# A change to a kernel

A Trainium2 kernel in raw Bass. Each change is traced through the code before it is run; then its result is given, and at the end why.

## The inputs

From the reference program:

~~~python
D_MODEL = 1024
BATCH = 1
SEQ = 1024
DEPTH = 2
DEC_BATCH = 8
DEC_SEQ = 1
PAST_LEN = 1024
PAGE_SIZE = 128
MIX_W = D_MODEL
POOL_W = MIX_W // 2
POOL_WINDOWS = (2, 4, 8, 16)
POOL_GROUPS = len(POOL_WINDOWS)
POOL_GC = POOL_W // POOL_GROUPS
POOL_HIST = max(POOL_WINDOWS) - 1
ATTN_W = MIX_W - POOL_W
HEAD_DIM = 64
VDIM = 2 * HEAD_DIM
N_HEADS = ATTN_W // VDIM
IN_W = POOL_W + 3 * ATTN_W
D_FF = 2816
CONV_W = 3
ROPE_THETA = 10000.0
Q_BLOCK = 128
EPS = 1e-6
kernel_name = "hymba_pool_diffattn_convffn_step"
F32 = jnp.float32
_drawn_inputs = setup_inputs
def setup_inputs(seed: int = 0) -> dict:
    key = jax.random.key(seed)
    ks = jax.random.split(key, 24)
    n = lambda i, shape: jax.random.normal(ks[i], shape, F32)
    n_pages = PAST_LEN // PAGE_SIZE
    n_used = DEC_BATCH * n_pages
    n_pool = n_used + max(1, n_used // 4)
    page_table = jax.random.permutation(ks[0], n_pool)[:n_used].reshape(DEC_BATCH, n_pages).astype(jnp.int32)
    return {
        "x_prompt": n(1, (BATCH, SEQ, D_MODEL)),
        "x_sample": n(2, (DEC_BATCH, DEC_SEQ, D_MODEL)),
        "cache_k": n(3, (DEPTH, n_pool, PAGE_SIZE, N_HEADS, VDIM)),
        "cache_v": n(4, (DEPTH, n_pool, PAGE_SIZE, N_HEADS, VDIM)),
        "state_pool": n(5, (DEPTH, DEC_BATCH, POOL_HIST, POOL_W)),
        "state_conv": n(6, (DEPTH, DEC_BATCH, CONV_W - 1, D_FF)),
        "page_table": page_table,
        "norm1_g": 1.0 + 0.02 * n(7, (DEPTH, D_MODEL)),
        "w_in": n(8, (DEPTH, D_MODEL, IN_W)) * D_MODEL ** -0.5,
        "pool_w": n(9, (DEPTH, POOL_GROUPS, POOL_GC, POOL_GC)) * POOL_GC ** -0.5,
        "pool_scale": 1.0 + 0.1 * n(10, (DEPTH, POOL_W)),
        "lam_q1": 0.1 * n(11, (DEPTH, HEAD_DIM)),
        "lam_k1": 0.1 * n(12, (DEPTH, HEAD_DIM)),
        "lam_q2": 0.1 * n(13, (DEPTH, HEAD_DIM)),
        "lam_k2": 0.1 * n(14, (DEPTH, HEAD_DIM)),
        "subln_g": 1.0 + 0.02 * n(15, (DEPTH, VDIM)),
        "w_out": n(16, (DEPTH, MIX_W, D_MODEL)) * MIX_W ** -0.5,
        "norm2_g": 1.0 + 0.02 * n(17, (DEPTH, D_MODEL)),
        "w_up": n(18, (DEPTH, D_MODEL, 2 * D_FF)) * D_MODEL ** -0.5,
        "conv_w": n(19, (DEPTH, CONV_W, D_FF)) * CONV_W ** -0.5,
        "conv_b": 0.01 * n(20, (DEPTH, D_FF)),
        "w_down": n(21, (DEPTH, D_FF, D_MODEL)) * D_FF ** -0.5,
        "final_g": 1.0 + 0.02 * n(22, (D_MODEL,)),
    }
def setup_inputs(seed=0):
    import zlib
    import numpy as np
    out = dict(_drawn_inputs(seed))
    spreads = {}
    factors = {'subln_g': 4.849, 'conv_b': 21.941, 'final_g': 8.065, 'norm2_g': 2.806}
    for name, (base, spread) in spreads.items():
        noise = np.random.default_rng([zlib.crc32(name.encode()), seed]).standard_normal(out[name].shape)
        drawn = base * np.exp(spread * noise) if base else spread * noise
        out[name] = __import__('jax').numpy.asarray(drawn.astype(out[name].dtype))
    for name, factor in factors.items():
        out[name] = (out[name] * factor).astype(out[name].dtype)
    return out
~~~

## The kernel

This version passes the check below. Parts that the changes do not touch are left out, as marked.

~~~python
import math
from contextlib import ExitStack
import numpy as np
import concourse.bass as bass
from concourse import mybir
F32 = mybir.dt.float32
F32R = mybir.dt.float32r
I32 = mybir.dt.int32
BF16 = mybir.dt.bfloat16
ALU = mybir.AluOpType
ACT = mybir.ActivationFunctionType
AX_X = mybir.AxisListType.X
P = 128
# ... lines 14 to 20 left out
N_HEADS, HEAD_DIM = 4, 64
# ... lines 22 to 28 left out
TW = T // NT
KC = D_MODEL // P
FC = D_FF // P
QT_N = SEQ // P
# ... lines 33 to 36 left out
PAIRS = KC // 2
# ... lines 38 to 47 left out
U_O, U_Z, U_FFN = 16, 24, 25
U_LAYER = U_FFN + 3 * FC
CHUNKS, RAW_CHUNKS, CHUNK_AT = 6, 3, 18
R_LAYER = U_LAYER + RAW_CHUNKS
ORDER = [7, 0, 6, 1, 5, 2, 4, 3]
FILL = [30, 36, 24, 34, 22, 32, 18, 20]
FILL_OUT = [27, 60, 63, 74, 66, 74, 66, 54]
FILL_TAIL = 20
# ... lines 56 to 63 stand in the diff
def rounds(i):
    return [list(range(a, min(a + 4, i + 1))) for a in range(0, i + 1, 4)]
def third(s, counts):
    return 0 if counts is FILL_OUT and s == 0 else counts[s] // 3
# ... lines 68 to 77 left out
for _name, _width in (("ident", P), ("ones", P), ("causal", P), ("rowsel", 8), ("partsel", 16), ("sign", 2),
# ... lines 79 to 91 left out
def constants(n_pool):
    c = np.zeros((P, CON_W), np.float32)
    def put(name, value, rows=slice(None)):
        a, w = CON[name]
        c[rows, a:a + w] = np.asarray(value, np.float32).reshape(-1, w) if np.ndim(value) else value
    put("ident", np.eye(P))
    put("ones", 1.0)
    put("causal", np.where(np.arange(P)[None, :] > np.arange(P)[:, None], MASKED, 0.0))
# ... lines 100 to 108 left out
    put("poolinv", np.broadcast_to([[1.0 / w for w in POOL_WINDOWS]], (P, 4)))
    put("poolhead", np.broadcast_to([[1.0 / min(t + 1, w) for w in POOL_WINDOWS for t in range(16)]], (P, 64)))
    li = [0.8 - 0.6 * math.exp(-0.3 * n) for n in range(DEPTH)]
    put("idx_at", np.broadcast_to([np.arange(DEPTH * N_HEADS) * GROUPS * n_pool], (P, DEPTH * N_HEADS)))
    put("lam_init", np.broadcast_to([li], (P, DEPTH)))
    put("one_minus", np.broadcast_to([[1.0 - x for x in li]], (P, DEPTH)))
# ... lines 115 to 123 left out
def hybrid_decoder_kernel(nc, x_prompt, x_sample, cache_k, cache_v, state_pool, state_conv, page_table, w_in, pool_w,
# ... lines 125 to 127 left out
    with ExitStack() as ctx:
        SBUF_AT = [16512]
        def sb(name, shape, dt=F32):
            width = 2 if dt == BF16 else 4
            at = SBUF_AT[0]
            SBUF_AT[0] += -(-math.prod(shape[1:]) * width // 32) * 32
            return nc.alloc_sbuf_tensor_at(name, shape, dt, offset=at)
        def over(name, shape, at, dt=F32):
            return nc.alloc_sbuf_tensor_at(name, shape, dt, offset=at)
        def sem(name):
            return ctx.enter_context(nc.semaphore(name))
        resid = sb("resid", [P, KC, T])
        act_hi = sb("act_hi", [P, KC, T], F32R)
        act_lo = sb("act_lo", [P, KC, T], F32R)
        LO_END = SBUF_AT[0]
        w_raw = sb("w_raw", [P, SLOTS, T])
        w_hi = sb("w_hi", [P, SLOTS, 1024], F32R)
        w_lo = sb("w_lo", [P, SLOTS, 1024], F32R)
# ... lines 146 to 152 stand in the diff
        rsv = sb("rsv", [P, QT_N + 1])
        rb16 = sb("rb16", [P, 16])
        rows_out = sb("rows_out", [P, P])
        v_dup = sb("v_dup", [8, P])
        parts_b = sb("parts_b", [P, P])
        utail = sb("utail", [P, 4, 23])
        lam = sb("lam", [P, 16])
        pages = sb("pages", [P, DEC_BATCH], I32)
        idx = sb("idx", [P, DEPTH * N_HEADS, DEC_BATCH], I32)
        ARENA_AT = SBUF_AT[0]
        arena = sb("arena", [P, 15360])
        assert SBUF_AT[0] <= 229368, SBUF_AT[0]
        def area(at, width):
            return arena[:, at:at + width]
# ... lines 167 to 182 left out
        parts_a = con[:, CON["causal"][0]:CON["causal"][0] + P]
# ... lines 184 to 212 left out
        bank = ctx.enter_context(nc.psum_tensor("bank", [P, 8, 512], F32))
        table_in, rope_in, params_in, lam_in_s, pages_in = (sem("table_in"), sem("rope_in"), sem("params_in"),
                                                            sem("lam_landed"), sem("pages_in"))
        x_in = [sem(f"x_in{i}") for i in range(QT_N + 1)]
        raw_in = [sem(f"raw_landed{i}") for i in range(SLOTS)]
        page_in = [sem(f"page_landed{i}") for i in range(4)]
        pw_in, st_in, sc_in, rot_in = (sem("pool_w_landed"), sem("state_pool_landed"), sem("state_conv_landed"),
                                       sem("rotated_landed"))
        k_out_s, v_out_s, ks_out_s, vs_out_s, u_out_s = (sem("k_stored"), sem("v_stored"), sem("k_sample_stored"),
                                                         sem("v_sample_stored"), sem("u_stored"))
        conv_out_s, pool_copy, y_out = sem("conv_stored"), sem("pool_copied"), sem("y_stored")
        y_spilled, o_spilled = [sem(f"y{h}_spilled") for h in range(N_HEADS)], [sem("o0_spilled"), sem("o1_spilled")]
        bank_full = [sem(f"bank{b}_full") for b in range(8)]
        bank_free = [sem(f"bank{b}_free") for b in range(8)]
        fg_full, fg_free = [sem("ffn0_full"), sem("ffn1_full")], [sem("ffn0_free"), sem("ffn1_free")]
        w_hi_done, w_lo_done = sem("w_hi_done"), sem("w_lo_done")
        chunk_hi, chunk_lo = sem("chunk_hi_done"), sem("chunk_lo_done")
        values_part = sem("values_part")
        chunk_in = [sem(f"chunk{c}_landed") for c in range(RAW_CHUNKS, CHUNKS)]
        sq_done, sum_done, hi_done, lo_done = sem("sq_done"), sem("square_sums"), sem("act_hi_done"), sem("act_lo_done")
        norm_rs, norm_diag = sem("norm_rs"), sem("norm_diag")
# ... lines 234 to 239 stand in the diff
        soft_min_done, soft_diag_done = sem("soft_min_done"), sem("soft_diag_done")
        soft_exp, soft_sum_done = sem("soft_exp_done"), sem("soft_sum_done")
        diag8_done = sem("self_weights_done")
        idx_ready, par_ready = sem("idx_ready"), sem("par_ready")
        ext0_done, rows_kept = sem("first_ext_done"), sem("conv_rows_kept")
        ext_done, taps0, tap1, conv_done = sem("ext_done"), sem("tap2_done"), sem("tap1_done"), sem("conv_done")
        silu_done, scaled_done, g_hi_done, g_lo_done = (sem("silu_done"), sem("gate_scaled"), sem("gate_hi_done"),
                                                        sem("gate_lo_done"))
        dve_step, act_step, lam_sum, lam_exp = sem("dve_step"), sem("act_step"), sem("lam_sum"), sem("lam_exp")
        last_up, end_mul, end_hi, end_lo = sem("last_up"), sem("end_scaled"), sem("end_hi_done"), sem("end_lo_done")
        g_in, g_ready = sem("final_g_landed"), sem("final_g_ready")
        row_sum, row_eps, row_rms = sem("row_squares"), sem("row_eps"), sem("row_rms")
        def c_(name, rows=slice(None)):
            a, w = CON[name]
            return con[rows, a:a + w]
        def c_at(name, n, width=1):
            a, _ = CON[name]
            return con[:, a + n:a + n + width]
        def sl(n, width):
            return slice(n, n + width) if isinstance(n, int) else bass.ds(n, width)
        def p_at(name, layer, n, width=1):
            a, _ = PAR[name]
            return par[:, layer, sl(n + a, width)]
        ident, ones = c_("ident"), c_("ones")
        cos, sin = c_("cos"), c_("sin")
# ... lines 265 to 279 left out
        USES, USE = [0] * 8, {}
        def claim(pe, name, b):
            USE[name] = (b, USES[b])
            if USES[b]:
                pe.wait_ge(bank_free[b], USES[b])
            USES[b] += 1
            return b
# ... lines 287 to 289 left out
        def full(eng, name):
            b, n = USE[name]
            eng.wait_ge(bank_full[b], n + 1)
            return b
        def freed(eng, name):
            b, n = USE[name]
            eng.wait_ge(bank_free[b], n + 1)
        def flat(b):
            return bank[:, b:b + 2, :].rearrange("p a b -> p (a b)")
# ... lines 299 to 358 left out
        def _(pe):
# ... lines 360 to 449 left out
            def last_values(l, n, banks):
                lead = KC // 2
                first = [(NT - 2, k) for k in range(lead)]
                both = [(t, k + d) for k in range(KC - lead) for t, d in ((NT - 2, lead), (NT - 1, 0))]
# ... lines 454 to 466 left out
            def first_out(l, banks):
                to = {}
                unit_ready(l, U_O)
                for t, n in FIRST_OUT:
                    c = CHUNK_ORDER[n]
                    if n == 0:
                        to[t] = claim(pe, ("g", l, U_O, t), next(banks))
                    if t == 0:
                        pe.wait_ge(chunk_lo, l * (CHUNKS + 1) + n + 1)
                    for a, (w, x) in enumerate(((w_hi, act_hi), (w_lo, act_hi), (w_hi, act_lo))):
# ... lines 477 to 481 left out
            def out_slice(l, m, t, b):
                claim(pe, ("g", l, U_O + m, t), b)
                unit_ready(l, U_O + m)
                for c in range(KC - 1):
                    for a, (w, x) in enumerate(((w_hi, act_hi), (w_lo, act_hi), (w_hi, act_lo))):
# ... lines 487 to 504 left out
            def y_part(l, h, banks):
                for t in range(NT):
                    b = claim(pe, ("y", l, h, t), next(banks))
# ... lines 508 to 513 left out
            def turn_k(it, r, b):
                claim(pe, ("kt", it, r), b)
# ... lines 516 to 518 left out
                for a in range(4):
                    i = 4 * r + a
                    ins = pe.transpose(bank[:, b, a * P:(a + 1) * P], k[:, i * P:(i + 1) * P], ident)
                ins.then_inc(bank_full[b], 1)
            def small_k(it, b=6):
                claim(pe, ("ks", it), b)
                pe.transpose(bank[0:8, b, 0:P], k_buf[it % 2][:, SEQ:T], ident).then_inc(bank_full[b], 1)
            def small_q(it):
                b = claim(pe, ("qs", it), 6)
                pe.wait_ge(roped, it * 2 + 2)
                pe.transpose(bank[0:8, b, 0:P], q_buf[it % 2][:, SEQ:T], ident).then_inc(bank_full[b], 1)
            def scores(it, s):
                i = ORDER[s]
                q, k = q_buf[it % 2], k_buf[it % 2]
                for c in range(2):
                    claim(pe, ("s", it, s, c), 2 + 2 * c)
                if s == 0:
                    pe.wait_ge(roped, it * 2 + 2)
                halves = [(2 + 2 * c, slice(c * HEAD_DIM, (c + 1) * HEAD_DIM)) for c in range(2)]
                for n, at in enumerate(range(0, i * P, 512)):
                    w = min(512, i * P - at)
                    for b, rows in halves:
                        pe.matmul(bank[:, b + n, 0:w], q[rows, i * P:(i + 1) * P], k[rows, at:at + w],
# ... lines 542 to 550 stand in the diff
                if r == 0:
                    freed(pe, ("s", it, s, 1))
                for n, i in enumerate(rounds(ORDER[s])[r]):
                    ins = pe.transpose(bank[:, b, n * P:(n + 1) * P], probs[s % 2][:, i * P:(i + 1) * P], ident)
                ins.then_inc(bank_full[b], 1)
            def weigh(it, s):
                b = claim(pe, ("o", it, s), 7)
# ... lines 558 to 560 left out
                for r, blocks in enumerate(rounds(i)):
                    freed(pe, ("p", it, s, r))
                    for n, j in enumerate(blocks):
# ... lines 564 to 566 left out
            def turn_out(it, n, b=6):
                claim(pe, ("to", it, n), b)
                if n == QT_N:
                    freed(pe, ("so", it))
                    pe.transpose(bank[:, b, 0:8], o_norm8, ident[0:8, 0:8]).then_inc(bank_full[b], 1)
                else:
                    freed(pe, ("o", it, n))
                    pe.transpose(bank[:, b, 0:P], o_norm, ident).then_inc(bank_full[b], 1)
            def turn_v(it, r, b):
                claim(pe, ("vt", it, r), b)
# ... lines 577 to 579 left out
                for a in range(4):
                    i = 4 * r + a
                    ins = pe.transpose(bank[:, b, a * P:(a + 1) * P], v_T[:, i * P:(i + 1) * P], ident)
                ins.then_inc(bank_full[b], 1)
# ... lines 584 to 591 stand in the diff
                b = claim(pe, ("sl", it), 6)
                pe.wait_ge(qk_done, it + 1)
                pe.matmul(bank[:, b, 16:32], ones, comp8, start=True, stop=True)
                pe.wait_ge(soft_diag_done, it + 1)
                pe.matmul(bank[:, b, 0:16], ones[0:16, :], soft_diag, start=True, stop=True
                          ).then_inc(bank_full[b], 1)
            def spread_sums(it):
                b = claim(pe, ("sw", it), 7)
                pe.wait_ge(soft_sum_done, it + 1)
                pe.matmul(bank[:, b, 0:16], ones, soft_sum, start=True, stop=True).then_inc(bank_full[b], 1)
            def sample_values(it, half):
                b = claim(pe, ("sv", it, half), 6)
# ... lines 604 to 613 left out
            def sample_out(it, b):
                claim(pe, ("so", it), b)
                sel = c_("partsel")
# ... lines 617 to 622 left out
            def z_tile(l, i):
                for j in range(PAIRS):
                    b = claim(pe, ("z", l, i, j), (1, 4)[j % 2])
# ... lines 626 to 628 left out
                    for a in range(2):
                        m = 2 * j + a
                        for n_, (w, x) in enumerate(((w_hi, act_hi), (w_lo, act_hi), (w_hi, act_lo))):
# ... lines 632 to 634 left out
            for l in range(DEPTH):
# ... lines 636 to 639 left out
                def u_out(j, i):
# ... lines 641 to 643 left out
                    b = claim(pe, ("g", l, j, T_ORDER[i]), next(banks))
# ... lines 645 to 657 left out
                b = claim(pe, ("rsv", l), 6)
                for t in range(QT_N):
                    pe.matmul(bank[:, b, t:t + 1], rb[:, t * P:(t + 1) * P], ident[:, 0:1], start=True, stop=True)
                pe.matmul(bank[0:16, b, QT_N:QT_N + 1], rb16[:, :], ident[:, 0:1], start=True, stop=True
# ... lines 662 to 678 left out
                b = claim(pe, ("ut", l), 6)
                for h in range(N_HEADS):
                    ins = pe.transpose(bank[0:POOL_HIST, b, h * P:(h + 1) * P], utail[:, h, 0:POOL_HIST], ident)
                ins.then_inc(bank_full[b], 1)
                b = claim(pe, ("us", l), 0)
                for h in range(N_HEADS):
                    ins = pe.transpose(bank[0:8, b, h * P:(h + 1) * P], utail[:, h, POOL_HIST:POOL_HIST + 8], ident)
                ins.then_inc(bank_full[b], 1)
                banks = ring((0, 1))
                for h in range(N_HEADS):
                    it = l * N_HEADS + h
                    final = h == N_HEADS - 1
                    if final:
# ... lines 692 to 694 left out
                    else:
                        items = [("in", u(h + 1), t) for u in (U_K, U_Q, U_V) for t in range(NT)]
                        if h == N_HEADS - 2:
                            items[7:] = [("values", U_V(h + 1), 0)]
                        fill = slices(l, items, banks)
# ... lines 700 to 706 stand in the diff
                            scores(it, s + 1)
                        elif not final:
                            scores(it + 1, 0)
                        if final and s == 0:
# ... lines 711 to 715 left out
                            turn_out(it - 1, QT_N - 1, 7)
# ... lines 717 to 719 left out
                            turn_out(it - 1, QT_N, 3)
# ... lines 721 to 725 left out
                        if s == 7 and not final:
# ... lines 727 to 730 left out
                        def some(n):
                            nonlocal left
                            n = 0 if final else n
                            take(fill, n)
                            left -= n
                        take(fill, part)
# ... lines 737 to 744 stand in the diff
                            some(2 if h else 0)
                            turn_v(it, 0, 5)
                            turn_v(it, 1, 3)
                            some(2)
                            small_v(it)
                            if h:
                                some(2)
                                turn_out(it - 1, QT_N, 5)
                        if s == 4:
                            if final:
# ... lines 755 to 761 stand in the diff
                                turn_k(it + 1, 0, 6)
                            take(fill, left - 4)
                            left = 4
                            if not final:
                                turn_k(it + 1, 1, 7)
                            sample_values(it, 0)
                        if s == 7:
                            if not final:
                                small_k(it + 1, 7)
                                some(left - 2)
                            else:
                                take(fill, 8)
# ... lines 774 to 779 stand in the diff
                            sample_out(it, next(banks))
                        weigh(it, s)
                it = l * N_HEADS + N_HEADS - 1
                take(fill, FILL_TAIL)
                turn_out(it, QT_N)
                z_tile(l, 0)
                turn_out(it, QT_N - 1)
# ... lines 787 to 804 left out
                def up_unit(u, n, i=0, between=None):
                    unit_ready(l, n, i * 6)
                    wait_group(u)
                    for k in range(KC):
                        if between and k == 1:
                            between()
                        for n_, (w, x) in enumerate(((w_hi, act_hi), (w_lo, act_hi), (w_hi, act_lo))):
# ... lines 812 to 815 left out
                def turn_conv_state():
                    b = claim(pe, ("cst", l), 6)
                    pe.wait_ge(sc_in, (l + 1) * 16 * KC)
                    for g in range(NT):
                        rows = min(P, 16 * FC - g * P)
                        ins = pe.transpose(bank[:, b, g * P:g * P + rows], conv_raw[0:rows, g, :],
                                           ident[0:rows, 0:rows])
                    ins.then_inc(bank_full[b], 1)
                def turn_kept():
                    b = claim(pe, ("kept", l), 7)
                    pe.wait_ge(rows_kept, (l + 1) * FC)
                    columns = area(7616, 18 * FC)
                    for g in range(4):
                        n = min(P, 18 * FC - g * P)
                        ins = pe.transpose(bank[0:n, b, g * P:(g + 1) * P], columns[:, g * P:g * P + n], ident)
                    ins.then_inc(bank_full[b], 1)
                def down_part(u, n, m, hi, lo, begins, ends):
                    for n_, (w, x) in enumerate(((w_hi, hi), (w_hi, lo), (w_lo, hi))):
# ... lines 834 to 863 left out
                def end_pair(i, j):
# ... lines 865 to 869 left out
                    for n, hi, lo in ((U_LAYER - 2, gate_hi, gate_lo), (U_LAYER - 1, last_hi, last_lo)):
                        last = n == U_LAYER - 1
# ... lines 872 to 931 left out
        def _(sp):
# ... lines 933 to 1006 left out
            def spread_q(it):
# ... lines 1008 to 1019 left out
                sp.dma_start(bq[:, 0:1024], q_rows.rearrange("b d -> (b d)").rearrange("(a n) -> a n", a=1)
                             .broadcast_to([P, 1024])).then_inc(q_spread, 16)
# ... lines 1022 to 1047 left out
            for l in range(DEPTH):
# ... lines 1049 to 1148 left out
                if l + 1 == DEPTH:
                    raw_taken(raw_of(DEPTH, 0))
                    sp.dma_start(g_row, final_g.broadcast_to([P, D_MODEL])).then_inc(g_in, 16)
# ... lines 1152 to 1165 left out
        def _(pool):
            def split_lo(l, n):
# ... lines 1168 to 1172 left out
                width = 896 if U_O <= n < U_Z else 1024
                slot = slot_of(l, n)
                pool.wait_ge(w_hi_done, l * U_LAYER + n + 1)
                pool.tensor_tensor(w_lo[:, slot, 0:width], w_raw[:, r % SLOTS, 0:width],
                                   w_hi[:, slot, 0:width].bitcast(F32), ALU.subtract).then_inc(w_lo_done, 1)
            neghalf = c_("neghalf")
            def power(ni, i):
                freed(pool, ("sums", ni, i))
                at = nrs[:, i * len(PARTS):(i + 1) * len(PARTS)]
                pool.tensor_tensor(at, at, neghalf.broadcast_to([P, len(PARTS)]), ALU.pow).then_inc(norm_rs, 1)
            def rms(it, n):
# ... lines 1184 to 1190 left out
                pool.tensor_tensor(ss, ss, eps, ALU.add).then_inc(rms_sum, 1)
# ... lines 1192 to 1216 left out
            for l in range(DEPTH):
# ... lines 1218 to 1233 left out
                for h in range(N_HEADS):
                    it = l * N_HEADS + h
                    final = h == N_HEADS - 1
# ... lines 1237 to 1303 left out
            for t in range(NT * len(PARTS)):
# ... lines 1305 to 1307 left out
                pool.tensor_tensor(ss, ss, c_("eps_d", rows), ALU.add).then_inc(row_eps, 1)
# ... lines 1309 to 1312 left out
        def _(act):
            class Steps:
# ... lines 1315 to 1320 left out
                def then(self, ins):
                    act.wait_ge(act_step, self(ins))
            step = Steps()
            def split_hi(l, n):
# ... lines 1325 to 1331 left out
                width = 896 if U_O <= n < U_Z else 1024
                act.activation(w_hi[:, slot_of(l, n), 0:width], w_raw[:, r % SLOTS, 0:width], ACT.Copy
                               ).then_inc(w_hi_done, 1)
            def norm(ni, gains, added, then_first, then_second):
# ... lines 1336 to 1348 left out
                def take_sums(i):
# ... lines 1350 to 1354 left out
                    act.activation(nrs[0:rows, at + 2:at + 3], bank[0:rows, b, 2:3], ACT.Identity,
                                   bias=c_("eps_d", slice(0, rows))).then_inc(bank_free[b], 1)
# ... lines 1357 to 1376 left out
            act.dma_start(lam_in[:, :, :].rearrange("p n x -> p (n x)"),
                          lambdas.broadcast_to([P, 4 * DEPTH * HEAD_DIM])).then_inc(lam_in_s, 16)
# ... lines 1379 to 1428 left out
            def exps(it, s):
                width = (ORDER[s] + 1) * P
# ... lines 1431 to 1434 left out
                st = stat[:, s % 2, :]
                act.wait_ge(att_bias, it * 2 * QT_N + 2 * s + 1)
                act.activation(probs[s % 2][:, 0:width], flat(b0)[:, 0:width], ACT.Exp, bias=st[:, 0:1], scale=-1.0,
                               accum_out=st[:, 4:5]).then_inc(bank_free[b0], 1)
                act.wait_ge(att_bias, it * 2 * QT_N + 2 * s + 2)
                act.activation(flat(b1)[:, 0:width], flat(b1)[:, 0:width], ACT.Exp, bias=st[:, 1:2], scale=-1.0,
                               accum_out=st[:, 5:6]).then_inc(exp1_done, 1)
# ... lines 1442 to 1453 left out
            def take_out(it, n):
                l, h = it // N_HEADS, it % N_HEADS
                at, width = block_of(n)
                b = full(act, ("to", it, n))
                gain = p_at("subln_g", l, 0)
                if h == N_HEADS - 1:
                    act.activation(act_hi[:, KC - 1, at:at + width], bank[:, b, 0:width], ACT.Copy, scale=gain
                                   ).then_inc(mix_hi_done, 1)
                else:
                    act.activation(q_buf[it % 2][:, at:at + width], bank[:, b, 0:width], ACT.Copy, scale=gain
                                   ).then_inc(bank_free[b], 1)
# ... lines 1465 to 1491 left out
            for l in range(DEPTH):
# ... lines 1493 to 1547 left out
                for h in range(N_HEADS):
                    it = l * N_HEADS + h
                    final = h == N_HEADS - 1
                    for s in range(QT_N):
                        after = (it, s + 1) if s + 1 < QT_N else (it + 1, 0)
# ... lines 1553 to 1563 left out
                        if s == 7 and not final:
                            take_small_q(it + 1)
                        if s + 1 < QT_N or not final:
                            exps(*after)
                        if len(rounds(ORDER[s])) > 1:
                            take_p(it, s, 1)
                        if not final:
                            for n in slices_in(s, FILL, SLICE, 0):
                                if h < N_HEADS - 2 or n < 7:
# ... lines 1573 to 1580 stand in the diff
                            take_v(it + 1, NT - 2)
                        if final and s == 0:
                            chunk_high(l, 4)
                        if s == 0:
                            take_small_v(it)
                            if h:
                                take_out(it - 1, QT_N)
                            if final:
# ... lines 1589 to 1591 left out
                        if s == 5:
                            if not final:
                                take_k_tok(it + 1)
                            take_values(it, 0)
                        if s == 7:
                            if not final:
# ... lines 1598 to 1601 left out
                        if final:
                            for n in slices_in(s, FILL_OUT, NT * SLICE_OUT):
                                split_hi(l, U_O + SLOTS + n)
                        else:
                            for n in slices_in(s, FILL, SLICE, 1):
                                if h < N_HEADS - 2 or n < 7:
# ... lines 1608 to 1613 stand in the diff
                square(it, QT_N)
                square(it, QT_N - 1)
                for n in range(sum(FILL_OUT) // (NT * SLICE_OUT), KC):
                    split_hi(l, U_O + SLOTS + n)
                take_out(it, QT_N)
                def added_z(i, j):
                    if i == 0 and j == PAIRS - 1:
                        take_out(it, QT_N - 1)
# ... lines 1622 to 1716 left out
            for i in range(NT):
                for n, (_, rows) in enumerate(PARTS):
# ... lines 1719 to 1722 left out
                    act.activation(squared[0:rows, :], flat(b)[0:rows], ACT.Square, accum_out=nrs[0:rows, t:t + 1]
# ... lines 1724 to 1729 left out
        def _(dve):
            class Steps:
# ... lines 1732 to 1735 left out
                    ins.then_inc(dve_step, 1)
                    return self.n
                def then(self, ins):
# ... lines 1739 to 1746 stand in the diff
                a, _ = PAR["norm1_g"]
                step(dve.tensor_scalar(par[:, l, a:a + 2 * KC], par[:, l, a:a + 2 * KC], math.sqrt(D_MODEL), None,
                                       ALU.mult))
# ... lines 1750 to 1755 left out
            def page_rows():
# ... lines 1757 to 1759 left out
                step.then(dve.tensor_copy(page_f, pages[:, :]))
                step.then(dve.tensor_scalar(page_f, page_f, float(GROUPS), c_("group"), ALU.mult, ALU.add))
                step.then(dve.tensor_tensor(idx_f, page_f[:, None, :].broadcast_to([P, DEPTH * N_HEADS, DEC_BATCH]),
                                            c_("idx_at").rearrange("p (n a) -> p n a", a=1).broadcast_to(
                                                [P, DEPTH * N_HEADS, DEC_BATCH]), ALU.add))
                dve.tensor_copy(idx[:, :, :], idx_f).then_inc(idx_ready, 1)
            def take_x(t):
                b = full(dve, ("x", t))
                rows = P if t < QT_N else 8
                g = flat(b).rearrange("p (k r) -> p k r", k=KC)
                dve.tensor_copy(resid[:, :, t * P:t * P + rows], g[:, :, 0:rows]).then_inc(bank_free[b], 1)
            def lambda_sums():
                dve.wait_ge(lam_in_s, 16)
                for n in range(2):
                    step.then(dve.tensor_tensor(lam_in[:, 2 * n, :], lam_in[:, 2 * n, :], lam_in[:, 2 * n + 1, :],
                                                ALU.mult))
                step.then(dve.tensor_reduce(lam[:, 0:2], lam_in[:, 0, :].rearrange("p (l d) -> p l d", l=DEPTH),
                                            AX_X, ALU.add))
                dve.tensor_reduce(lam[:, 2:4], lam_in[:, 2, :].rearrange("p (l d) -> p l d", l=DEPTH), AX_X,
                                  ALU.add).then_inc(lam_sum, 1)
# ... lines 1780 to 1790 left out
            def lambdas_ready():
                dve.wait_ge(lam_exp, 1)
                step.then(dve.tensor_tensor(lam[:, 0:2], lam[:, 4:6], lam[:, 6:8], ALU.subtract))
                step.then(dve.tensor_tensor(lam[:, 0:2], lam[:, 0:2], c_("lam_init"), ALU.add))
                step(dve.tensor_scalar(lam[:, 10:12], lam[:, 0:2], -1.0, None, ALU.mult))
                for l in range(DEPTH):
                    sign = c_("sign", slice(0, 16))
                    step(dve.scalar_tensor_tensor(out=lam[0:16, 8 + l:9 + l], in0=sign[:, 1:2],
                                                  scalar=lam[0:16, l:l + 1], in1=sign[:, 0:1],
                                                  op0=ALU.mult, op1=ALU.add))
                dve.wait_ge(dve_step, step.n)
            def norm(ni, gains, add_pair, between=None):
# ... lines 1803 to 1809 left out
                def branch(i, n):
# ... lines 1811 to 1814 left out
                    sq, width = sq_buf[i % 2], (PAIRS >> n) * TW
                    ins = dve.tensor_tensor(sq[:, 0:width], sq[:, 0:width], sq[:, width:2 * width], ALU.add)
# ... lines 1817 to 1866 left out
            def rope_sum(it, dst):
                dve.wait_ge(dve_step, step.n)
                dve.tensor_tensor(dst, dst, rot_of(it), ALU.add).then_inc(roped, 1)
# ... lines 1870 to 1874 left out
            def rope_q_sum(it):
# ... lines 1876 to 1879 left out
                dve.tensor_tensor(comp8, qk8[:, None, :].broadcast_to([P, 2, 8]),
                                  c_("compsel").rearrange("p (c a) -> p c a", a=1).broadcast_to([P, 2, 8]),
                                  ALU.mult).then_inc(qk_done, 1)
            def pooled(l):
# ... lines 1884 to 1908 left out
                def pool(h):
# ... lines 1910 to 1916 left out
                    for k in range(h + 1):
                        back, lo = 1 << k, (2 << k) - 1
                        dst = (pool_a, pool_b)[k % 2]
                        step.then(dve.tensor_tensor(dst[:, lo:1167], src[:, lo - back:1167 - back], src[:, lo:1167],
                                                    ALU.add))
# ... lines 1922 to 1927 left out
                    step.then(dve.scalar_tensor_tensor(out=d[:, SEQ:T], in0=src[:, 1039 + 15:1167:16],
                                                       scalar=c_at("poolinv", h), in1=ue[:, 1039 + 15:1167:16],
                                                       op0=ALU.mult, op1=ALU.subtract))
                    step.then(dve.tensor_tensor(d[:, 0:16], src[:, 15:31], c_at("poolhead", h * 16, 16), ALU.mult))
# ... lines 1932 to 1947 left out
                step(dve.tensor_copy(rb16[:, 0:8], rb[:, SEQ:T]))
                step(dve.tensor_copy(rb16[:, 8:16], rb[:, SEQ:T]))
                dve.wait_ge(dve_step, step.n)
# ... lines 1951 to 1957 stand in the diff
                width = (ORDER[s] + 1) * P
                st = stat[:, s % 2, :]
                freed(dve, ("s", it, s, 0))
                dve.wait_ge(exp1_done, it * QT_N + s + 1)
                step.then(dve.reciprocal(st[:, 7:8], st[:, 5:6]))
                step.then(dve.tensor_scalar(st[:, 7:8], st[:, 7:8], st[:, 4:5], neg_lam[it // N_HEADS], ALU.mult,
                                            ALU.mult))
                b = USE["s", it, s, 1][0]
                pr = probs[s % 2][:, 0:width]
                dve.scalar_tensor_tensor(out=pr, in0=flat(b)[:, 0:width], scalar=st[:, 7:8], in1=pr, op0=ALU.mult,
                                         op1=ALU.add).then_inc(bank_free[b], 1)
                dve.tensor_scalar(st[:, 3:4], st[:, 4:5], VDIM * EPS, st[:, 4:5], ALU.mult, ALU.mult
                                  ).then_inc(eps_done, 1)
            def normalise(it, n):
                dve.wait_ge(att_rms, it * (QT_N + 1) + turn_of(it, n) + 1)
                if n == QT_N:
                    b = USE["so", it][0]
                    dve.tensor_scalar(o_norm8, bank[0:8, b, 0:P], ss8, None, ALU.mult).then_inc(bank_free[b], 1)
                else:
                    b = USE["o", it, n][0]
                    dve.tensor_scalar(o_norm, bank[:, b, 0:P], stat[:, n % 2, 6:7], None, ALU.mult
                                      ).then_inc(bank_free[b], 1)
            def mix_low(l, n):
                at, width = block_of(n)
                dve.wait_ge(mix_hi_done, l * (QT_N + 1) + turn_of(N_HEADS - 1, n) + 1)
                b = USE["to", l * N_HEADS + N_HEADS - 1, n][0]
                dve.scalar_tensor_tensor(out=act_lo[:, KC - 1, at:at + width], in0=bank[:, b, 0:width],
                                         scalar=p_at("subln_g", l, 0),
                                         in1=act_hi[:, KC - 1, at:at + width].bitcast(F32),
                                         op0=ALU.mult, op1=ALU.subtract).then_inc(bank_free[b], 1)
            def k_sum(it, b):
                dve.wait_ge(k_mul, it * DEC_BATCH + b + 1)
                src = page[:, b % 4, :, :].rearrange("p j (c d) -> p j c d", c=2)
                dve.tensor_reduce(s_score[:, :, b, :].rearrange("p c j -> p j c"), src, AX_X, ALU.add
                                  ).then_inc(k_red, 1)
            def take_v(it, r):
# ... lines 1994 to 1999 left out
                dve.tensor_tensor(v_tok[:, 4 * r:4 * r + 4, :], bank[:, b, :].rearrange("p (a b) -> p a b", a=4),
                                  rsv[:, 4 * r:4 * r + 4].rearrange("p (a b) -> p a b", b=1).broadcast_to([P, 4, P]),
# ... lines 2002 to 2006 left out
            def soft_least(it):
                b = full(dve, ("sm", it))
                dve.tensor_reduce(soft_row, bank[0:16, b, 0:P], AX_X, ALU.min).then_inc(bank_free[b], 1)
                freed(dve, ("sm", it))
                dve.tensor_scalar(soft_diag, ident[0:16, 0:16], soft_row, None, ALU.mult).then_inc(soft_diag_done, 1)
            def soft_shift(it):
                b = full(dve, ("sl", it))
                past, least = bank[:, b, 0:16], bank[:, b, 32:48]
                step.then(dve.tensor_copy(soft_own, bank[:, b, 16:32]))
                step.then(dve.tensor_tensor(least, past, soft_own, ALU.min))
                step.then(dve.tensor_tensor(soft.rearrange("p c b j -> p (c b) j")[:, :, 0:RUN],
                                       s_score.rearrange("p c b j -> p (c b) j"),
                                       least.rearrange("p (n a) -> p n a", a=1).broadcast_to([P, 16, RUN]),
                                       ALU.subtract))
                dve.tensor_tensor(soft.rearrange("p c b j -> p (c b) j")[:, :, RUN], soft_own, least,
                                  ALU.subtract).then_inc(bank_free[b], 1)
            def soft_sums(it):
                dve.wait_ge(soft_exp, it + 1)
                dve.tensor_reduce(soft_sum, soft.rearrange("p c b j -> p (c b) j")[:, :, 0:RUN], AX_X, ALU.add
                                  ).then_inc(soft_sum_done, 1)
            def soft_weights(it):
# ... lines 2028 to 2031 left out
                step.then(dve.tensor_tensor(total, total, soft.rearrange("p c b j -> p (c b) j")[:, :, RUN], ALU.add))
                step.then(dve.reciprocal(bank[:, b, 16:32], total))
                step.then(dve.tensor_scalar(bank[:, b, 24:32], bank[:, b, 24:32], neg_lam[l], None, ALU.mult))
                step(dve.tensor_tensor(second.rearrange("p j b -> p b j"), soft[:, 1, :, :],
                                       ratio[:, 1].broadcast_to([P, 8, RUN + 1]), ALU.mult))
                step.then(dve.tensor_tensor(wts.rearrange("p j b -> p b j"), soft[:, 0, :, :],
                                            ratio[:, 0].broadcast_to([P, 8, RUN + 1]), ALU.mult))
                dve.tensor_tensor(wts, wts, second, ALU.add).then_inc(bank_free[b], 1)
                freed(dve, ("sw", it))
                dve.tensor_tensor(diag8, ident[0:8, 0:8], wts[0:8, RUN, :], ALU.mult).then_inc(diag8_done, 1)
            def add_out(l, n):
# ... lines 2043 to 2045 left out
                dve.tensor_tensor(rows, bank[:, b, 0:TW], rows, ALU.add).then_inc(bank_free[b], 1)
# ... lines 2047 to 2050 left out
            for l in range(DEPTH):
                def add_down(i, j):
                    if l:
# ... lines 2054 to 2056 left out
                        dve.tensor_tensor(rows, pair(l - 1, u[0]), rows, ALU.add).then_inc(fg_free[u[0]], 1)
# ... lines 2058 to 2067 left out
                combine(it, 0)
                for h in range(N_HEADS):
                    it = l * N_HEADS + h
                    final = h == N_HEADS - 1
# ... lines 2072 to 2077 stand in the diff
                            maxima(*after)
                        if final and s == 0:
                            chunk_low(l, 2)
# ... lines 2081 to 2087 stand in the diff
                        if h == N_HEADS - 2 and s == 7:
                            chunk_low(l, 1)
                        if final and s == 0:
                            take_v(it, 0)
                            take_v(it, 1)
                        if final and s == 1:
                            add_out(l, 0)
# ... lines 2095 to 2100 stand in the diff
                        if final and s >= 1:
                            for n in slices_in(s, FILL_OUT, SLICE_OUT, 0):
                                if n >= 2:
                                    add_out(l, n)
                        if s == 5:
                            soft_weights(it)
                        if final and s >= 1:
                            mix_low(l, s - 1)
                        if final and s == 0:
                            for c in (3, 4, 6, 5):
                                chunk_low(l, c)
                        for b in ((), (0, 1, 2, 3), (4, 5), (6, 7))[s] if final and s < 4 else KEYS_IN[s]:
                            k_sum(it, b)
                        if s == 3:
# ... lines 2115 to 2123 stand in the diff
                        elif s == 5:
                            rope_q_parts(it + 1)
                            rope_q_sum(it + 1)
                it = l * N_HEADS + N_HEADS - 1
                normalise(it, QT_N)
                normalise(it, QT_N - 1)
# ... lines 2130 to 2132 left out
                def add_z(i, j):
# ... lines 2134 to 2137 left out
                    dve.tensor_tensor(rows, bank[:, b:b + 2, 0:TW], rows, ALU.add).then_inc(bank_free[b], 1)
# ... lines 2139 to 2161 left out
                def taps(c):
                    dve.wait_ge(taps0, l * FC + c + 1)
                    dve.scalar_tensor_tensor(out=conv_c, in0=ext[:, 1:1049], scalar=p_at("conv_w", l, c + FC),
                                             in1=conv_c, op0=ALU.mult, op1=ALU.add).then_inc(tap1, 1)
                    dve.wait_ge(tap1, l * FC + c + 1)
                    dve.scalar_tensor_tensor(out=conv_c, in0=ext[:, 0:1048], scalar=p_at("conv_w", l, c),
                                             in1=conv_c, op0=ALU.mult, op1=ALU.add).then_inc(conv_done, 1)
# ... lines 2169 to 2177 left out
                def add_rows(i, first_use, blocks):
                    for m in blocks:
                        u = ffn_use(l, i, first_use + m)
                        f_full(dve, u)
                        dve.tensor_tensor(tiles(resid[:, m, :]), grp(u[0]), tiles(resid[:, m, :]), ALU.add
# ... lines 2183 to 2223 left out
            def add_last(i, j):
# ... lines 2225 to 2227 left out
                dve.tensor_tensor(rows, pair(DEPTH - 1, u[0]), rows, ALU.add).then_inc(fg_free[u[0]], 1)
# ... lines 2229 to 2265 left out
    rows = []
# ... lines 2267 to 2289 left out
~~~

## The check

Each version is built for the chip and then run in the instruction-level simulator with its race detector on. The run must end, and the outputs must be finite and agree with the reference within bounds. A version can fail by a data race, a semaphore race, a deadlock, NaN or inf, wrong values, a read of memory that it has not written, or a refusal by the build. The simulator fills memory that was never written with NaN and refuses most reads of bytes that still belong to an earlier tile.

## Change 1, to the kernel above

~~~diff
--- before.py
+++ after.py
@@ -56,8 +56,9 @@
 CHUNK_ORDER = (0, 1, 2, 3, 4, 6, 5)
 FIRST_OUT = [(0, 0), (0, 1), (0, 2), (1, 0), (1, 1), (1, 2), (0, 3), (0, 4), (1, 3), (0, 5), (0, 6), (1, 4), (1, 5),
              (1, 6)]
-KEYS_IN = [(0, 1), (2, 3), (4, 5), (6, 7), (), (), (), ()]
+KEYS_IN = [(0, 1), (2, 3), (4,), (5, 6, 7), (), (), (), ()]
 AHEAD = [4, 0, 0, 0, 0, 0, 6, 0]
+LATE = (1, 2, 3, 4)
 SLICE, SLICE_OUT = 3 * KC, 3 * (KC - 1)
 assert sum(FILL) == 9 * SLICE and sum(FILL_OUT) + FILL_TAIL == KC * NT * SLICE_OUT
 RING_U = (2, 5, 0, 3, 1, 4)
@@ -146,7 +147,7 @@
         CON_AT = SBUF_AT[0]
         con = sb("con", [P, CON_W])
         par = sb("par", [P, DEPTH, P])
-        mask = sb("mask", [P, 2, P], BF16)
+        mask = sb("mask", [P, P], BF16)
         stat = sb("stat", [P, 2, 8])
         small = sb("small", [P, 48])
         nrs = sb("nrs", [P, QT_N + 1])
@@ -234,6 +235,7 @@
         d_done, y_sent, roped, qk_done = (sem("pool_d_done"), sem("y_done"), sem("roped"), sem("self_scores"))
         q_spilled, q_spread = sem("q_spilled"), sem("q_spread")
         k_mul, k_red = sem("k_multiplied"), sem("k_reduced")
+        masked = sem("masked")
         att_bias, exp1_done, eps_done, att_sq, att_rms = (sem("att_bias"), sem("exp1_done"), sem("att_eps"),
                                                           sem("att_squares"), sem("att_rms"))
         mix_hi_done, rms_sum = sem("mix_hi_done"), sem("rms_sum")
@@ -542,9 +544,7 @@
                                   start=True, stop=True)
                 last = [bank[:, b + i // 4, (i % 4) * P:(i % 4 + 1) * P] for b, _ in halves]
                 for c, (b, rows) in enumerate(halves):
-                    pe.matmul(last[c], q[rows, i * P:(i + 1) * P], k[rows, i * P:(i + 1) * P], start=True, stop=False)
-                for c, (b, rows) in enumerate(halves):
-                    pe.matmul(last[c], mask[:, 0, :], mask[:, 1, :], start=False, stop=True
+                    pe.matmul(last[c], q[rows, i * P:(i + 1) * P], k[rows, i * P:(i + 1) * P], start=True, stop=True
                               ).then_inc(bank_full[b], 1)
             def turn_p(it, s, r):
                 b = claim(pe, ("p", it, s, r), 6)
@@ -584,8 +584,8 @@
             def small_v(it, b=6):
                 claim(pe, ("vs", it), b)
                 pe.transpose(bank[0:8, b, 0:P], v_T[:, SEQ:T], ident).then_inc(bank_full[b], 1)
-            def turn_minima(it):
-                b = claim(pe, ("sm", it), 6)
+            def turn_minima(it, b):
+                claim(pe, ("sm", it), b)
                 pe.wait_ge(soft_min_done, it + 1)
                 pe.transpose(bank[0:16, b, 0:P], soft_min, ident).then_inc(bank_full[b], 1)
             def spread_minima(it):
@@ -700,7 +700,7 @@
                         counts = FILL
                     for s in range(QT_N):
                         part = third(s, counts)
-                        if s == 1:
+                        if s == 1 or (s == 5 and not final):
                             for b in (3, 5):
                                 idle(pe, b)
                         if s + 1 < QT_N:
@@ -737,8 +737,12 @@
                         some(AHEAD[s])
                         if s == 5:
                             spread_sums(it)
+                        late = not final and s in LATE
+                        if s == 7:
+                            some(3)
                         if s >= 1:
-                            turn_out(it, s - 1)
+                            if not late:
+                                turn_out(it, s - 1)
                         elif h:
                             turn_out(it - 1, QT_N - 1)
                         if s == 0:
@@ -755,7 +759,7 @@
                                 take(fill, 6)
                                 left -= 6
                             some(3)
-                            turn_minima(it)
+                            turn_minima(it, 6 if final else 5)
                         if s == 5:
                             if not final:
                                 some(3)
@@ -774,6 +778,8 @@
                                 left -= 8
                             sample_values(it, 1)
                         take(fill, left)
+                        if late:
+                            turn_out(it, s - 1, 3 if s == 4 else 6)
                         if s == 4:
                             spread_minima(it)
                         if s == 7:
@@ -1573,8 +1579,10 @@
                                     (take_k, take_q, take_v)[n // NT](it + 1, n % NT)
                         if final and s == 0:
                             chunk_high(l, 3)
+                        late = not final and s in LATE
                         if s >= 1:
-                            take_out(it, s - 1)
+                            if not late:
+                                take_out(it, s - 1)
                         elif h:
                             take_out(it - 1, QT_N - 1)
                         if h == N_HEADS - 2 and s == 7:
@@ -1608,6 +1616,8 @@
                                     (take_k, take_q, take_v)[n // NT](it + 1, n % NT)
                             if h == N_HEADS - 2 and s == 7:
                                 take_v(it + 1, NT - 1)
+                            if late:
+                                take_out(it, s - 1)
                             if s in (3, 6):
                                 split_hi(l, (U_K, U_Q)[s // 6](h + 2))
                 it = l * N_HEADS + N_HEADS - 1
@@ -1739,8 +1749,7 @@
                     dve.wait_ge(dve_step, self(ins))
             step = Steps()
             dve.wait_ge(table_in, 16)
-            step(dve.tensor_copy(mask[:, 0, :], ident))
-            step(dve.tensor_copy(mask[:, 1, :], c_("causal")))
+            step(dve.tensor_copy(mask[:, :], c_("causal")))
             step(dve.memset(nrs[:, :], 1.0))
             dve.wait_ge(params_in, 16)
             for l in range(DEPTH):
@@ -1951,7 +1960,12 @@
             def maxima(it, s):
                 width = (ORDER[s] + 1) * P
                 for c in range(2):
-                    b = full(dve, ("s", it, s, c))
+                    full(dve, ("s", it, s, c))
+                both = bank[:, 2:6, :].rearrange("p (c b) x -> p c (b x)", c=2)[:, :, width - P:width]
+                dve.tensor_tensor(both, both, mask[:, None, :].broadcast_to([P, 2, P]), ALU.add).then_inc(masked, 1)
+                dve.wait_ge(masked, it * QT_N + s + 1)
+                for c in range(2):
+                    b = USE["s", it, s, c][0]
                     dve.tensor_reduce(stat[:, s % 2, c:c + 1], flat(b)[:, 0:width], AX_X, ALU.min
                                       ).then_inc(att_bias, 1)
             def combine(it, s):
@@ -2072,6 +2086,9 @@
                     for s in range(QT_N):
                         after = (it, s + 1) if s + 1 < QT_N else (it + 1, 0)
                         follows = s + 1 < QT_N or not final
+                        ahead, behind = s == QT_N - 1 and not final, s == 1 and not final
+                        if ahead:
+                            normalise(it, s - 1)
                         if h == N_HEADS - 2 and s == 7:
                             chunk_low(l, 0)
                         if follows:
@@ -2081,7 +2098,8 @@
                         if s == 5:
                             soft_sums(it)
                         if s >= 1:
-                            normalise(it, s - 1)
+                            if not ahead and not behind:
+                                normalise(it, s - 1)
                         elif h:
                             normalise(it - 1, QT_N - 1)
                             normalise(it - 1, QT_N)
@@ -2095,6 +2113,8 @@
                             add_out(l, 1)
                         if follows:
                             combine(*after)
+                        if behind:
+                            normalise(it, s - 1)
                         if s == 0 and not final:
                             take_v(it, 0)
                             take_v(it, 1)
@@ -2115,9 +2135,9 @@
                             soft_minima(it)
                         if s == 4:
                             soft_least(it)
+                            soft_shift(it)
                             if not final:
                                 rope_k(it + 1)
-                            soft_shift(it)
                         if final:
                             for n in slices_in(s, FILL_OUT, SLICE_OUT, 1):
                                 add_out(l, n)
~~~

### Trace

1. Hunks in order.
 - `KEYS_IN` becomes `(4,)`, `(5, 6, 7)`; `LATE = (1, 2, 3, 4)` is new.
 - `mask` shrinks to `[P, P]` BF16; semaphore `masked` is new.
 - `scores` drops the mask matmul; the diagonal matmul stops and signals.
 - `turn_minima` takes its bank; s = 4 uses bank 5 when not final.
 - PE also calls `idle` on banks 3 and 5 at s = 5.
 - `some(3)` is added at s = 7; `turn_out(it, s - 1)` goes late for s 1..4, on bank 3 at s = 4 and otherwise bank 6.
 - ACT `take_out` goes late for the same s.
 - DVE fills the one-plane mask; `maxima` adds it in PSUM.
 - DVE `normalise(it, s - 1)` moves to the top at s = 7 (`ahead`) and after `combine(*after)` at s = 1 (`behind`).
 - `soft_shift` moves before `rope_k`.

2. Mask add. `bank[:, 2:6, :]` with c = 2 gives banks 2,3 and banks 4,5 as rows of 1024. For s = 0, i = 7, width is 1024 and columns 896..1023 are the diagonal block in banks 3 and 5. For s = 1, i = 0, columns are 0..127 of banks 2 and 4. The last, s = 7, i = 3, gives 384..511. The PE writes its diagonal at `b + i // 4`, column `(i % 4) * P`, which agrees. One input is in PSUM, the other is SBUF bf16, and the output is fp32: the Trainium skill's page "PSUM — Partial Sum Buffer" allows one PSUM tensor input and 4-byte writes. Legal.

3. Who orders the reductions after the add? The add increments `masked` once per (it, s), and `dve.wait_ge(masked, it * QT_N + s + 1)` waits for 1, 2, ... up to 64 for eight heads. Both `full` waits precede the add. `att_bias` still rises by two per call. The score's row is the query and its column the key, and `causal` masks column > row, as the old identity product did. The old flags `start=True, stop=False` have no unfinished partner left. Closed.

4. Mask bytes. The copy of `causal` follows `table_in` and is a counted step, so later `step.then` waits cover it well before the first score. Placement falls by 256 bytes per partition. Closed.

5. Bank 5 for `turn_minima` at s = 4. Scores for s = 4 (i = 5) use banks 3 and 5 without claiming them. In that trip `turn_p` for r = 0 waits `freed(pe, ("s", it, s, 1))`, and `combine` itself waited for the release of score 0. The scores issued at the top of s = 4 are i = 2, banks 2 and 4 only. At s = 5 the new `idle` pair precedes scores with i = 4, width 640, which need 3 and 5 again. The body of `idle` is left out; its use at s = 1 is the same. Bank 5 is released by `soft_least`, bank 3 by `take_out(it, 3)`, both in trip 4 and neither needing a PE step of trip 5. Closed.

6. Could the late turns deadlock? At s = 1 PE takes its remaining fill, then `turn_out(it, 0)`, then `weigh(it, 1)`. ACT reads its second group of slices and then calls `take_out(it, 0)`, the same order. DVE reaches `normalise(it, 0)` after `combine(it, 2)`, whose scores PE issued at the top of trip 1. At s = 4 `spread_minima` follows the late turn, and `soft_shift` can wait for it since `normalise(it, 3)` came earlier. No cycle in printed lines.

7. s = 7 counts. FILL[7] = 20, third is 6 and is taken twice, so 8 remain, assuming `left` starts at the rest. `some(3)` leaves 5, `some(left - 2)` leaves 2. The last slice ends only at 216, after `turn_out(it, 6)`, so ACT's `take_out` still comes first. For h = 2 the body of `last_values` is partly left out. Nothing printed breaks.

8. `o_norm` reuse. `normalise(it, 1)` overwrites `o_norm` while `turn_out(it, 0)` is now late. `normalise(it, 1)` waits `att_rms`, which follows the squares of the output of `weigh(it, 1)`, issued after that transpose. The Trainium skill's page "TensorE: Matmul & The Clock Gate" states that MATMULs complete in program order. So the read is finished. At s = 7, `turn_out(it, 5)` precedes `weigh(it, 6)`, which protects the early `normalise(it, 6)`. Closed.

9. Keys. The `page` slot is b % 4; `k_sum(it, 5)` moves from s = 2 to s = 3, order 0..7 kept, each behind `k_mul`. Key 5 does not gate 6 or 7 in the printed lines. The final head uses its own tuple. Closed.

10. The `behind` move and `stat`. `combine(it, s)` ends with a write of `st[:, 3:4]`, `st = stat[:, s % 2, :]`, then `eps_done`. Pool's `rms(it, n)` does `pool.tensor_tensor(ss, ss, eps, ALU.add)`; the line binding `eps` is left out, but this column is the per-row eps that `eps_done` announces. What keeps `combine(it, 2)` from overwriting `stat[:, 0, 3]` before `rms(it, 0)` reads it? Both have parity 0.

11. In the old order trip 1 ran `normalise(it, 0)` first, with `dve.wait_ge(att_rms, it * (QT_N + 1) + turn_of(it, n) + 1)`. That wait put Pool's read before `combine(it, 2)`. All trips had this shape: `normalise(it, 1)` before `combine(it, 3)`, `normalise(it, 6)` before `combine(it + 1, 0)`. Now at s = 1 the wait comes after the write.

12. Does another chain close it? `combine(it, 2)` waits on `freed` of score 0 and on `exp1_done`, from ACT, which waits on `att_bias` (DVE) and through it on the scores (PE). PE issues those scores at the top of trip 1, before any fill with its `w_lo_done` wait. Pool's `rms(it, 0)` can begin only after `weigh(it, 0)`, the end of trip 0, so no trip-0 wait covers it. The `k_sum` of trip 1, which waits on Pool, stands after `combine`. ACT's opening lines of the trip are left out; a Pool wait there would be a rescue, and none is printed.

13. Weighing. Mask add, bank moves, late turns and `o_norm` close. What remains is the eps column of parity 0, written by DVE in `combine(it, 2)` while Pool's read for turn 0 has lost its ordering. It is met in the first head, and an unordered pair is reported on any timing. A value error would come only if Pool were slow. Two unseen spots, the `eps` binding and ACT's opening lines, leave some room for a pass. The forecast is a data race.

Verdict before the run: it fails with a data race (chance of passing: 27 in 100).

### Result

The version failed with a data race.

~~~text
RaceCondition: Single-core race (core 0)
WRITE(stat_58) without proper synchronization with prior op READ(stat_58) which is Pool instruction #28, but this WRITE is only synchronized with Pool instructions through #25.
Prior Instruction I-10655 :  PL TensorTensor wait:S[att_eps]>=1 out=[dt.float32@stat_58_set+6:[[16, 128], [1, 1]]] in=[dt.float32@stat_58_set+6:[[16, 128], [1, 1]], dt.float32@stat_58_set+3:[[16, 128], [1, 1]]] op=AluOpType.add  update:S[rms_sum]++1
Current Instruction I-14301 : DVE TensorScalarPtr out=[dt.float32@stat_58_set+3:[[16, 128], [1, 1]]] in=[dt.float32@stat_58_set+4:[[16, 128], [1, 1]], 0.000128, dt.float32@stat_58_set+4:[[16, 128], [1, 1]]] op0=AluOpType.mult reverse0=False op1=AluOpType.mult reverse1=False apply_transpose=False is_tensor_scalar_addr=False is_scalar_tensor_tensor=False is_tensor_tensor_scan=False negate_second_output=False  update:S[att_eps]++1
~~~

## Trying a fix

Steps 10 to 12 found it. The READ is Pool's `rms(it, 0)` add of `stat_58` columns 6 and 3. The WRITE is `combine(it, 2)` on column 3; #28 and #25 are Pool instructions, the read and the last one covered. The repair is to supply the `att_rms` wait before that write.

~~~diff
--- before.py
+++ after.py
@@ -1981,4 +1981,6 @@
                 dve.scalar_tensor_tensor(out=pr, in0=flat(b)[:, 0:width], scalar=st[:, 7:8], in1=pr, op0=ALU.mult,
                                          op1=ALU.add).then_inc(bank_free[b], 1)
+                if s == 2:
+                    dve.wait_ge(att_rms, it * (QT_N + 1) + turn_of(it, 0) + 1)
                 dve.tensor_scalar(st[:, 3:4], st[:, 4:5], VDIM * EPS, st[:, 4:5], ALU.mult, ALU.mult
                                   ).then_inc(eps_done, 1)
~~~

The wait has the count `normalise(it, 0)` uses, so the read precedes the write as before the change. It stands after both score banks are released, and the old order waited even earlier, so it adds no cycle. `normalise` stays behind `combine`. The risk is a second fault that the race hid: the early `normalise(it, 6)` at s = 7 needs ACT's square before `exps(it + 1, 0)`, in lines left out, and the bodies of `idle` and `slices` are unseen too. Chance of passing: 76 in 100.

The patched version passed the check.

The run confirms that one wait on `att_rms` before the `st[:, 3:4]` write is enough in the simulator; the patched version was not run on a chip. The patch cures the fault. It keeps the whole change. Outside the final head only the `st[:, 3:4]` write and its `eps_done` are held back further, since `normalise(it, 0)` waits for the same count right after them. In the final head the wait is redundant. The write could instead stand after that `normalise`. The feared cycle at s = 7, a likely risk resting on left-out lines, did not appear.

## Why change 1 failed

The deciding rule is that a write which reuses a slot that another engine has read must be ordered after that engine's read, by a wait on that reader or by a chain of waits that leads back to it. Before the change the wait inside `normalise(it, 0)` did that for the eps write, although it stood there for another purpose. The Trainium skill's page "Trainium Architecture — The Big Picture" says that the engines run in parallel and that unsynchronised concurrent access to the same memory is a real hazard. A chip could therefore add the eps of turn 2 (row block 6, by `ORDER`) to the squares of turn 0 (row block 7) if Pool runs late (not run).

The trace in hindsight. The forecast was right, and steps 10 to 12 decided it. The recounts hold for 64 adds of `masked`, 256 bytes less for `mask`, 8, 5 and 2 at s = 7, and 216 for the last slice.

Step 10 rested on the unprinted binding of `eps`; the message shows column +3. Step 12 rested on the unprinted opening lines of the ACT trip and on unseen Pool waits; the message shows that no sufficient wait was there. Step 5 leaned on the unseen body of `idle` and step 7 on the partly unseen body of `last_values`; the patched version keeps both, which clears those doubts in the simulator.

To carry over. When a consumer that waits on another engine is moved behind a producer on the same queue, list every write of that producer into storage that is used again, and check that each one is still ordered after the other engine's last read of the old contents, by another wait or chain of waits if the moved one no longer comes first.
